# A change to a kernel

A Trainium2 kernel in Tile. Each change is traced through the code before it is run; then its result is given, and at the end why.

## The inputs

From the reference program:

~~~python
D_MODEL = 1024
BATCH = 1
SEQ = 1024
DEPTH = 1
N_Q_HEADS = 8
N_KV_HEADS = 2
HEAD_DIM = 64
WINDOW = 128
ATTN_BLOCK = WINDOW
ROPE_THETA = 10000.0
MLSTM_HEADS = 4
MLSTM_HEAD_DIM = 128
MLSTM_CHUNK = 64
CONV_WIDTH = 4
D_FF = -(-8 * D_MODEL // (3 * 256)) * 256
NORM_EPS = 1e-6
ATTN_Q_WIDTH = N_Q_HEADS * HEAD_DIM
ATTN_KV_WIDTH = N_KV_HEADS * HEAD_DIM
MLSTM_WIDTH = MLSTM_HEADS * MLSTM_HEAD_DIM
IN_SPLIT_SIZES = (ATTN_Q_WIDTH, ATTN_KV_WIDTH, ATTN_KV_WIDTH,
                  MLSTM_WIDTH, MLSTM_WIDTH, MLSTM_WIDTH, MLSTM_WIDTH,
                  MLSTM_HEADS, MLSTM_HEADS, D_MODEL, D_MODEL)
IN_WIDTH = sum(IN_SPLIT_SIZES)
RET_HEADS = 8
DSA_HEADS = 8
RET_WIDTH = RET_HEADS * HEAD_DIM
DSA_WIDTH = DSA_HEADS * HEAD_DIM
MIX_WIDTH = RET_WIDTH + DSA_WIDTH
IDX_HEADS = 8
IDX_DIM = 64
TOPK_MAX = 256
RET_CHUNK = 128
Q_BLOCK = 128
D_FF_2 = 2816
CONV_WIDTH_2 = 3
EPS = 1e-6
_drawn_inputs = setup_inputs
def setup_inputs(seed=0):
    out = dict(first_inputs(seed))
    for name, value in second_inputs(seed + 1).items():
        if name != "x":
            out[name + "_2"] = value
    return out
def setup_inputs(seed=0):
    import zlib
    import numpy as np
    out = dict(_drawn_inputs(seed))
    spreads = {}
    factors = {'conv_b': 8.0,
     'attn_sinks': 7.722,
     'mix_norm_post_2': 4.027,
     'ffn_norm_pre_2': 3.753,
     'ffn_norm_post_2': 5.511,
     'conv_b_2': 7.57}
    for name, (base, spread) in spreads.items():
        noise = np.random.default_rng([zlib.crc32(name.encode()), seed]).standard_normal(out[name].shape)
        drawn = base * np.exp(spread * noise) if base else spread * noise
        out[name] = __import__('jax').numpy.asarray(drawn.astype(out[name].dtype))
    for name, factor in factors.items():
        out[name] = (out[name] * factor).astype(out[name].dtype)
    return out
~~~

## The kernel

This version passes the check below. Parts that the changes do not touch are left out, as marked.

~~~python
import itertools
import math
from contextlib import ExitStack
import numpy as np
import concourse.bass as bass
from concourse import mybir
F32 = mybir.dt.float32
F32R = mybir.dt.float32r
BF16 = mybir.dt.bfloat16
I32 = mybir.dt.int32
AF = mybir.ActivationFunctionType
ALU = mybir.AluOpType
AX = mybir.AxisListType
P = 128
S = 1024
D = 1024
NT = S // P
KT = D // P
NF = 22
EPS = 1e-6
HALF = 512
# ... lines 22 to 50 left out
    def at(self, lag, fn, early=False):
# ... lines 52 to 55 left out
class Builder:
    def __init__(self, tc, I, out, dbg=None):
        self.tc, self.nc, self.I, self.out, self.dbg = tc, tc.nc, I, out, dbg or {}
    def pool(self, es, name, bufs=1, space=None):
        kw = dict(name=name, bufs=bufs, reuse_waits="tile")
        if space is not None:
            kw["space"] = space
        return es.enter_context(self.tc.tile_pool(**kw))
    def setup(self, es):
        nc = self.nc
        self.big = self.pool(es, "big", 3)
        self.wp = self.pool(es, "wp")
        self.cp = self.pool(es, "cp")
        self.rows = self.pool(es, "rows", 3)
        self.psp = es.enter_context(self.tc.tile_pool(name="psp", bufs=8, space=bass.MemoryType.PSUM))
        self.dram = es.enter_context(self.tc.tile_pool(name="dram", bufs=1, space=bass.MemoryType.DRAM))
        self.ident = self.cp.tile([P, P], F32, name="ident")
        nc.sync.dma_start(self.ident, self.I["ident"])
        self.cols = self.cp.tile([P, NCOLS], F32, name="cols")
        nc.sync.dma_start(self.cols, self.I["cols"])
        self.ones = self.cp.tile([P, P], F32, name="ones")
        nc.vector.memset(self.ones, 1.0)
        self.ccol = self.cp.tile([P, KT], F32, name="ccol")
        nc.sync.dma_start(self.ccol, self.I["c"])
        self.mhalf = self.cp.tile([P, 8], F32, name="mhalf")
        nc.vector.memset(self.mhalf, -0.5)
        self.zeros = self.cp.tile([P, 8], F32, name="zeros")
        nc.vector.memset(self.zeros, 0.0)
    def ps(self):
        return self.psp.tile([P, 512], F32, tag="pa", bufs=3, name="pa")
    def pd(self):
        return self.psp.tile([P, 512], F32, tag="pd", bufs=4, name="pd")
    def bigtile(self, shape, dt):
        return self.big.tile(shape, dt, tag="big", name="big")
    def mm3(self, ps, lh, ll, rh, rl, start, stop):
        mm = self.nc.tensor.matmul
        mm(ps, lh, rh, start=start, stop=False)
        mm(ps, lh, rl, start=False, stop=False)
        mm(ps, ll, rh, start=False, stop=stop)
    def row(self, src):
        t = self.rows.tile([P, D], F32, tag="row", name="row")
        self.nc.sync.dma_start(t, src.partition_broadcast(P))
        return t
    def rstd(self, pool, ssum, n, width, eps=EPS):
        nc = self.nc
        v = pool.tile([P, width], F32, tag="rs_v", bufs=8, name="rs_v")
        nc.vector.tensor_scalar(v, ssum, 1.0 / n, eps, op0=ALU.mult, op1=ALU.add)
        r = pool.tile([P, width], F32, tag="rs_r", bufs=8, name="rs_r")
        nc.gpsimd.tensor_tensor(out=r, in0=v, in1=self.mhalf[:, :width], op=ALU.pow)
        return r
    def transpose_split(self, x, tbl, big, kt0, nkt):
        nc = self.nc
        for g in range(0, nkt, 4):
            ps = self.ps()
            for k in range(4):
                nc.tensor.transpose(ps[:, k * P : (k + 1) * P], x[:, (g + k) * P : (g + k + 1) * P], self.ident)
            src = ps.rearrange("p (k t) -> p k t", k=4)
            hi, lo = (big[:, i, kt0 + g : kt0 + g + 4, tbl * P : (tbl + 1) * P] for i in range(2))
            nc.scalar.activation(hi, src, AF.Copy)
            nc.vector.tensor_sub(lo, src, hi.bitcast(F32))
    def dense(self, pool, bigs, held, w0, names, x_src, x_mid, x_dst, rows, rows2, conv, ahead=None):
        nc = self.nc
        steps = Steps()
        W = {("o", i): w for i, w in enumerate(w0)}
        src = lambda kind, i: self.I["wu"][UNITS[names.get(kind, kind)] + i]
        grow, arow, shift = rows
        mid, nxt = [], []
        def fetch(kind, i, lags, **kw):
            W[kind, i] = self.weights_later(steps, src(kind, i), lags, **kw)
        def after(lag, fn):
            steps.at(math.ceil(lag), fn, early=lag != int(lag))
        def run(slots):
            for slot in slots:
                steps.run(early=True)
                slot()
# ... lines 131 to 137 stand in the diff
            junk = pool.tile([P, D], BF16, tag="junk", bufs=1, name="junk")
            nc.scalar.activation(junk[:, : x.shape[1]], x, AF.Square, accum_out=ss)
        def column(tag, width=1):
            return pool.tile([P, width], F32, tag=tag, bufs=8, name=tag)
        def residual(tb, y, r, xin, dst, row, shift, lags):
            ss = column("ss")
            def add():
                x = xin()
                nc.vector.scalar_tensor_tensor(x, y, r, x, op0=ALU.mult, op1=ALU.add)
                nc.sync.dma_start(dst[tb * P : (tb + 1) * P, :], x)
                if row is not None:
                    square(x, ss)
                    after(lags[1], lambda: scale(x, self.rstd(pool, ss, D, 1)))
            def scale(x, r2):
                def apply():
                    nc.vector.scalar_tensor_tensor(y, x, r2, row, op0=ALU.mult, op1=ALU.mult)
                    if shift is not None:
                        nc.gpsimd.tensor_tensor(out=y, in0=y, in1=shift, op=ALU.add)
                after(lags[2], apply)
            after(lags[0], add)
        def turn(x, tb, dst):
            if tb % 4 == 0:
                dst.append(self.bigtile([P, 2, KT, HALF], F32R))
            self.transpose_split(x[:, tb, :], tb % 4, dst[-1], 0, KT)
        mix = self.bigtile([P, NT, D], F32)
        sss = pool.tile([P, NT, 4], F32, name="mss")
        def part(u, tb, ps):
            c = slice(u * 256, (u + 1) * 256)
            nc.vector.tensor_mul(mix[:, tb, c], ps[:, :256], grow[:, c])
            square(ps[:, :256], sss[:, tb, u : u + 1])
        def proj(u, tb):
            def slot():
                part(u, tb, self.tok_major(bigs, tb, *W["o", u], 256))
                if u == 3:
                    xin = load(tb, x_src)
                    ss = column("ss")
                    nc.vector.reduce_sum(ss, sss[:, tb, :], axis=AX.X)
                    residual(tb, mix[:, tb, :], self.rstd(pool, ss, D, 1), lambda: xin, x_mid, arow, shift, (1, 1, 0.5))
                    if tb == 3:
                        for i in range(4):
                            after(2 * i + 0.5, lambda t=i: turn(mix, t, mid))
                    if tb == 7:
                        for i in range(4):
                            after((i if shift is None else 2 * i) + 0.5, lambda t=4 + i: turn(mix, t, mid))
            return slot
        def hid_tile(shape):
            return pool.tile(shape, F32R, tag="hid", bufs=3 if conv else 4, name="hid")
        for tb, ps in held.items():
            part(0, tb, ps)
        first = [tb for tb in (5, 6, 7, 0, 1, 2, 3, 4) if tb not in held] if held else list(range(NT))
        slots = [(0, tb) for tb in first] + [(1, tb) for tb in range(NT)]
        slots += [(2, 0), (2, 1), (3, 0), (3, 1)] + [(u, tb) for tb in range(2, NT) for u in (2, 3)]
        calls = {(1, 0): lambda: fetch("o", 2, (1, 2, 3, 4)), (1, 5): lambda: fetch("o", 3, (3, 3, 4, 4)),
                 (3, 1): lambda: fetch("gu", 0, (4, 5, 6, 7), dst=hid_tile), (2, 6): lambda: fetch("gu", 1, (4, 5, 6, 7))}
        if ("o", 1) not in W:
            calls[0, 0] = lambda: fetch("o", 1, range(4, 8))
        run([(lambda s=s: (calls.get(s, int)(), proj(*s)())) for s in slots])
        hidden, acc = {}, []
        rows2 = rows2()
        def gate_up(f):
            w = W["gu", f]
            prev, pss, cs = [None, None], {}, {}
            def convolve(h, j, ps):
                col = j * NF + f
                wc = [self.cols[:, C_CONV2W + i * 2 * NF + col : C_CONV2W + i * 2 * NF + col + 1] for i in range(3)]
                bc = self.cols[:, C_CONV2B + col : C_CONV2B + col + 1]
                raw = pool.tile([P, 2 + HALF], F32, tag=f"raw{j}", bufs=2, name="craw")
                if h == 0:
                    nc.gpsimd.memset(raw[:, 0:2], 0.0)
                else:
                    nc.gpsimd.tensor_copy(raw[:, 0:2], prev[j][:, HALF : HALF + 2])
                prev[j] = raw
                nc.scalar.activation(raw[:, 2:], ps, AF.Copy)
                cv = cs[j] = pool.tile([P, HALF], F32, tag=f"cv{j}", bufs=2, name="cv")
                nc.scalar.activation(cv, ps, AF.Identity, scale=wc[2], bias=bc)
                nc.vector.scalar_tensor_tensor(cv, raw[:, 1 : 1 + HALF], wc[1], cv, op0=ALU.mult, op1=ALU.add)
                nc.vector.scalar_tensor_tensor(cv, raw[:, 0:HALF], wc[0], cv, op0=ALU.mult, op1=ALU.add)
            def product(h):
# ... lines 216 to 218 left out
                g, u = (cs[0], cs[1]) if conv else (pss[0], pss[1])
# ... lines 220 to 223 left out
                nc.gpsimd.tensor_tensor(out=lo, in0=sg, in1=hi.bitcast(F32), op=ALU.subtract)
            def slot(h, j, half):
# ... lines 226 to 230 left out
                if half:
                    if conv:
# ... lines 233 to 236 left out
        def down(gs, tb, c):
            if not acc:
                acc.append(self.bigtile([P, NT, D], F32))
# ... lines 240 to 242 left out
            for n, f in enumerate(fs):
                w = W["dn", f // 2]
                cw = slice(f % 2 * D + c * 512, f % 2 * D + (c + 1) * 512)
# ... lines 246 to 249 left out
            else:
                nc.vector.tensor_add(a, a, ps)
        def both(gs, tb):
            for c in range(2):
                down(gs, tb, c)
        def finish(tb, xin, row):
            a = acc[0][:, tb, :]
            ss = column("ss")
            square(a, ss)
            def scale():
                r = self.rstd(pool, ss, D, 1)
                nc.gpsimd.tensor_tensor(out=a, in0=a, in1=rows2[0], op=ALU.mult)
                residual(tb, a, r, xin, x_dst, row, None, (1, 1, 1))
            after(1, scale)
        def units(seq, nxt_unit):
            for i, (kind, n) in enumerate(seq):
                slots = gate_up(n) if kind == "gu" else [lambda tb=tb: both((n,), tb) for tb in range(NT)]
                if (kind, n) != ("gu", 0):
                    fetch(*(seq + [nxt_unit])[i + 1], range(4, 8))
                run(slots)
        seq, ready = [], 0
        G = NF // 2
        for g in range(G - 1 if ahead is None else G - 2):
            n = min(NF, 2 * g + 3)
            seq += [("gu", f) for f in range(ready, n)] + [("dn", g)]
            ready = n
        seq += [("gu", f) for f in range(ready, NF)]
        if not conv:
            a, b = gate_up(0), gate_up(1)
            run(a[:4] + b[:4] + a[4:])
            fetch("gu", 2, range(4))
            run(b[4:])
            seq = seq[2:]
        units(seq, ("dn", G - 1 if ahead is None else G - 2))
        if ahead is None:
            g = G - 1
            xs = self.bigtile([P, NT, D], F32)
            for tb in range(NT):
                nc.sync.dma_start(xs[:, tb, :], x_mid[tb * P : (tb + 1) * P, :])
            halves = [slice(c * 512, (c + 1) * 512) for c in range(2)]
            ready = []
            def store(tb, y, r, parts):
                x = xs[:, tb, :]
                for h in parts:
                    nc.vector.scalar_tensor_tensor(x[:, h], y[:, h], r, x[:, h], op0=ALU.mult, op1=ALU.add)
                    nc.sync.dma_start(x_dst[tb * P : (tb + 1) * P, h], x[:, h])
            def slot(tb):
                ss, st = column("ss2", 2), column("ss")
                y = pool.tile([P, D], F32, tag="xin", bufs=2, name="yout")
                for c, h in enumerate(halves):
                    down((g,), tb, c)
                    a = acc[0][:, tb, h]
                    square(a, ss[:, c : c + 1])
                    nc.gpsimd.tensor_tensor(out=y[:, h], in0=a, in1=rows2[0][:, h], op=ALU.mult)
                if ready:
                    store(*ready.pop(), [slice(0, D)])
                nc.vector.tensor_add(st, ss[:, 0:1], ss[:, 1:2])
                ready.append((tb, y, self.rstd(pool, st, D, 1)))
            run([lambda tb=tb: slot(tb) for tb in range(NT)])
            store(*ready.pop(), halves)
            return None, None
        g = (G - 2, G - 1)
        (unit, then), fn = ahead
        def end(tb):
            xin = []
            steps.at(1, lambda: xin.append(load(tb, x_mid)), early=True)
            finish(tb, lambda: xin[0], rows2[1])
            after(5.5, lambda: turn(acc[0], tb, nxt))
        def merged(tb, c):
            down(g, tb, c)
            if c:
                end(tb)
# ... lines 322 to 337 stand in the diff
    def column_sums(self, acc):
        pss = [self.pd() for _ in range(2)]
        for k in range(KT):
            self.nc.tensor.matmul(pss[k // 4][:, k % 4 * P : (k % 4 + 1) * P], acc[:, k * P : (k + 1) * P], self.ones, start=True, stop=True)
        return pss
    def ada_rest(self, j):
        nc = self.nc
        tile = lambda: self.rows.tile([P, D], F32, tag="row", name="row")
        g = (R_GPOSTM, None, R_GPREF, R_GPOSTF)[j]
        c0 = D * (2 + j)
        acc = tile()
        nc.gpsimd.memset(acc, 0.0)
        nc.sync.dma_start(acc[0:1, :], self.I["b_ada"][:, c0 : c0 + D])
        raws = []
        for k in range(KT + 1):
            if k < KT:
                raws.append(tile())
                nc.sync.dma_start(raws[k], self.I["w_ada"][k * P : (k + 1) * P, c0 : c0 + D])
            if k:
                nc.vector.scalar_tensor_tensor(acc, raws[k - 1], self.ccol[:, k - 1 : k], acc, op0=ALU.mult, op1=ALU.add)
                yield
        if g is not None:
            gv = tile()
            nc.sync.dma_start(gv[0:1, :], self.I["rowvecs"][g : g + 1, :])
        for c in range(2):
            cs = slice(c * 512, (c + 1) * 512)
            ps = self.pd()
            nc.tensor.matmul(ps, self.ones, acc[:, cs], start=True, stop=True)
            if g is None:
                nc.vector.tensor_copy(acc[0:1, cs], ps[0:1, :])
            else:
                nc.vector.scalar_tensor_tensor(acc[0:1, cs], ps[0:1, :], 1.0 if j == 2 else 0.0, gv[0:1, cs], op0=ALU.add, op1=ALU.mult)
            yield
        nc.sync.dma_start(self.modrow[j : j + 1, :], acc[0:1, :])
    def first_norm(self, pool, gp):
        nc, I = self.nc, self.I
        xt = self.bigtile([P, KT, S], F32)
        stg = [self.bigtile([P, 4, 2048], F32) for _ in range(2)]
        acc = pool.tile([P, 2048], F32, name="ada_acc")
        ss = pool.tile([P, NT], F32, name="n1_ss")
        eps = pool.tile([P, 1], F32, name="n1_eps")
        nc.gpsimd.memset(eps, EPS)
        nc.gpsimd.memset(acc, 0.0)
        xs = []
        ada = lambda k: nc.sync.dma_start(stg[k // 4][:, k % 4, :], I["w_ada"][k * P : (k + 1) * P, 0:2048])
        for tb in range(NT):
            xin = pool.tile([P, D], F32, tag="xin", bufs=6, name="xin")
            nc.sync.dma_start(xin, I["x"][tb * P : (tb + 1) * P, :])
            xs.append(xin)
            if tb == 5:
                self.load_rope(gp)
                nc.sync.dma_start(acc[0:1, :], I["b_ada"][:, 0:2048])
            if tb >= 5:
                ada(tb - 5)
        for k in range(3, KT):
            ada(k)
        def stat(tb):
            junk = pool.tile([P, D], BF16, tag="junk", bufs=1, name="junk")
            m = ss[:, tb : tb + 1]
            nc.scalar.activation(junk, xs[tb], AF.Square, scale=D ** -0.5, accum_out=m)
            nc.gpsimd.tensor_tensor(out=m, in0=m, in1=eps, op=ALU.add)
            nc.gpsimd.tensor_tensor(out=m, in0=m, in1=self.mhalf[:, 0:1], op=ALU.pow)
        def scale(tb):
            nc.scalar.activation(xs[tb], xs[tb], AF.Copy, scale=ss[:, tb : tb + 1])
        def turn(tb):
            for g in range(2):
                ps = self.ps()
                for k in range(4):
                    kt = g * 4 + k
                    nc.tensor.transpose(ps[:, k * P : (k + 1) * P], xs[tb][:, kt * P : (kt + 1) * P], self.ident)
                nc.scalar.activation(xt[:, g * 4 : g * 4 + 4, tb * P : (tb + 1) * P], ps.rearrange("p (k t) -> p k t", k=4), AF.Copy)
        pipeline(NT, [stat, scale, turn])
        rope_rest = self.rope_tables(pool)
        halves = [slice(0, D), slice(D, 2 * D)]
        for k in range(KT):
            for c in halves if k == KT - 1 else (slice(0, 2 * D),):
                nc.vector.scalar_tensor_tensor(acc[:, c], stg[k // 4][:, k % 4, c], self.ccol[:, k : k + 1], acc[:, c], op0=ALU.mult, op1=ALU.add)
        ab = gp.tile([P, 2, KT], F32, name="n1_ab")
        for i in range(2):
            pss = self.column_sums(acc[:, halves[i]])
            for q, ps in enumerate(pss):
                c = slice(q * 4, q * 4 + 4)
                src = ps.rearrange("p (k t) -> p k t", k=4)[:, :, 0]
                if i == 0:
                    nc.vector.tensor_copy(ab[:, 1, c], src)
                else:
                    nc.vector.scalar_tensor_tensor(ab[:, 0, c], src, 1.0, self.cols[:, C_GPREM + q * 4 : C_GPREM + q * 4 + 4], op0=ALU.add, op1=ALU.mult)
        rope_rest()
        return xt, ab
    def modulate(self, xt, ab, big, h, k):
        nc = self.nc
        src = xt[:, k, h * HALF : (h + 1) * HALF]
        a, b = ab[:, 0, k : k + 1], ab[:, 1, k : k + 1]
        nc.vector.tensor_scalar(src, src, a, b, op0=ALU.mult, op1=ALU.add)
        hi = big[:, 0, k, :]
        nc.scalar.activation(hi, src, AF.Copy)
        return lambda: nc.vector.tensor_tensor(out=big[:, 1, k, :], in0=src, in1=hi.bitcast(F32), op=ALU.subtract)
    def tok_major(self, bigs, tb, wh, wl, n):
        big, tok = bigs[tb // 4], slice(tb % 4 * P, (tb % 4 + 1) * P)
        ps = self.pd()
        for k in range(KT):
            w = slice(k * n, (k + 1) * n)
            self.mm3(ps[:, :n], big[:, 0, k, tok], big[:, 1, k, tok], wh[:, w], wl[:, w], k == 0, k == KT - 1)
        return ps
    def weights_later(self, steps, src, lags, n=2048, lo_engine=None, dst=None):
        nc = self.nc
        raw = self.wp.tile([P, n], F32, tag="raw", bufs=1, name="raw")
        nc.sync.dma_start(raw, src)
        w = []
        m = n // len(lags)
        def piece(i):
            if i == 0:
                for tag in ("whi", "wlo"):
# ... lines 451 to 457 stand in the diff
    def t1k(self, name):
        return self.mx.tile([P, 256], F32, tag="t1k", bufs=self.rings[0], name=name)
    def t2k(self, name, dt=F32):
        return self.mx.tile([P, 512], dt, tag="t2k", bufs=self.rings[1], name=name)
    def rotate(self, src, heads, tb):
        nc = self.nc
        n = heads * 64
        cos, sin = self.cos[:, tb, :], self.sin[:, tb, :]
        a, b = self.t1k("ra")[:, :n], self.t1k("rb")[:, :n]
        sv, av, bv = (x.rearrange("p (h d) -> p h d", d=64) for x in (src, a, b))
        nc.vector.tensor_tensor(out=av, in0=sv, in1=cos[:, None, :].to_broadcast([P, heads, 64]), op=ALU.mult)
        for o, i in ((0, 32), (32, 0)):
            nc.vector.tensor_tensor(
                out=bv[:, :, o : o + 32], in0=sv[:, :, i : i + 32],
                in1=sin[:, None, o : o + 32].to_broadcast([P, heads, 32]), op=ALU.mult)
        nc.gpsimd.tensor_tensor(out=a, in0=a, in1=b, op=ALU.add)
        return a
    def split_keys(self, k, st):
        nc = self.nc
        v = st.rearrange("p (h v e d) -> p h v e d", h=2, v=2, e=2)
        kv = k.rearrange("p (h d) -> p h d", h=2)[:, :, None, :].to_broadcast([P, 2, 2, 64])
        nc.scalar.activation(v[:, :, 0], kv, AF.Copy)
        nc.gpsimd.tensor_tensor(out=v[:, :, 1], in0=kv, in1=v[:, :, 0].bitcast(F32), op=ALU.subtract)
    def stack_keys(self, st, dsts, tb, ps):
        nc = self.nc
        for i in range(4):
            nc.tensor.transpose(ps[:, i * P : (i + 1) * P], st[:, i * P : (i + 1) * P].bitcast(F32), self.ident)
        for h, dst in enumerate(dsts):
            nc.scalar.activation(
                dst[:, :, tb * P : (tb + 1) * P], ps[:, h * 256 : (h + 1) * 256].rearrange("p (v t) -> p v t", t=P), AF.Copy)
    def split_heads(self, src):
        nc = self.nc
        st = self.t2k("qs", F32R)
        v = st.rearrange("p (h v d) -> p h v d", h=4, v=2)
        sv = src.rearrange("p (h d) -> p h d", d=64)
        nc.scalar.activation(v[:, :, 0, :], sv, AF.Copy)
        nc.gpsimd.tensor_tensor(out=v[:, :, 1, :], in0=sv, in1=v[:, :, 0, :].bitcast(F32), op=ALU.subtract)
        return st
    def stack_heads(self, st, dst, dve=False):
        nc = self.nc
        ps = self.ps()
        for h in range(4):
            nc.tensor.transpose(ps[:, h * P : (h + 1) * P], st[:, h * P : (h + 1) * P].bitcast(F32), self.ident)
        if dve:
            nc.vector.tensor_copy(dst, ps)
        else:
            nc.scalar.activation(dst, ps, AF.Copy)
    def load_rope(self, pool):
        self.posi = pool.tile([P, NT], I32, name="posi")
        self.nc.sync.dma_start(self.posi, self.I["pos"])
        self.inv = pool.tile([P, 32], F32, name="inv")
        self.nc.sync.dma_start(self.inv, self.I["inv_freq"].partition_broadcast(P))
    def rope_tables(self, tmp):
        nc = self.nc
        pos = tmp.tile([P, NT], F32, name="posf")
        nc.vector.tensor_copy(pos, self.posi)
        inv = self.inv
        r = tmp.tile([P, NT, 32], F32, name="rang")
        k = tmp.tile([P, NT, 32], F32, name="rk")
        nc.vector.tensor_tensor(
            out=r, in0=pos[:, :, None].to_broadcast([P, NT, 32]), in1=inv[:, None, :].to_broadcast([P, NT, 32]), op=ALU.mult)
        for scale in (4096.0, 1.0):
            nc.vector.tensor_scalar(k, r, 1.0 / (2 * math.pi * scale), MAGIC, op0=ALU.mult, op1=ALU.add)
            nc.vector.tensor_scalar(k, k, MAGIC, None, op0=ALU.subtract)
            for piece in TWO_PI:
                nc.vector.scalar_tensor_tensor(r, k, -piece * scale, r, op0=ALU.mult, op1=ALU.add)
        cs = self.rows.tile([P, 2, NT, 64], F32, tag="row", name="cs1")
        cos, sin = cs[:, 0], cs[:, 1]
        lim = 3.1415925
        c = tmp.tile([P, NT, 32], F32, name="rc")
        nc.vector.tensor_scalar(c, r, math.pi / 2, None, op0=ALU.add)
        nc.vector.tensor_scalar(k, c, math.pi, -2 * math.pi, op0=ALU.is_gt, op1=ALU.mult)
# ... lines 530 to 549 left out
    def swa_unit(self, steps, g, kt, va):
        nc = self.nc
        sink, nsink = self.sinks[:, g * 4 : (g + 1) * 4], self.nsinks[:, g * 4 : (g + 1) * 4]
        def project(tb, ps):
# ... lines 554 to 562 left out
            def scores():
                keys = slice((tb + 1 - nk) * P, (tb + 1) * P)
                nm = self.mx.tile([P, 4], F32, tag="sw_nm", bufs=3, name="sw_nm")
                den = it["den"] = self.mx.tile([P, 4], F32, tag="sw_den", bufs=4, name="sw_den")
# ... lines 567 to 581 left out
                es = self.mx.tile([P, 4], F32, tag="sw_es", bufs=3, name="sw_es")
# ... lines 583 to 622 left out
    def mlstm_gates(self, gates, pool):
# ... lines 624 to 627 left out
        for kind, dst in enumerate((ig, f)):
# ... lines 629 to 644 left out
        nc.vector.scalar_tensor_tensor(f, f, 0.0, e, op0=ALU.min, op1=ALU.subtract)
# ... lines 646 to 691 left out
    def mlstm_units(self, pool, p):
# ... lines 693 to 697 left out
        def conv(w, j, h, ps):
            ft = w * 4 + 2 * p + j
            wc = [self.cols[:, C_CONVW + i * 8 + ft : C_CONVW + i * 8 + ft + 1] for i in range(4)]
            raw = self.mx.tile([P, 3 + HALF], F32, tag="craw", bufs=2, name="craw")
            if h == 0:
                nc.gpsimd.memset(raw[:, 0:3], 0.0)
            else:
                nc.gpsimd.tensor_copy(raw[:, 0:3], prev[w, j][:, HALF : HALF + 3])
            prev[w, j] = raw
            nc.scalar.activation(raw[:, 3:], ps, AF.Copy)
            cv = self.t2k("cv")
            nc.scalar.activation(cv, ps, AF.Identity, scale=wc[3], bias=self.cols[:, C_CONVB + ft : C_CONVB + ft + 1])
            for i in (2, 1, 0):
                nc.vector.scalar_tensor_tensor(cv, raw[:, i : i + HALF], wc[i], cv, op0=ALU.mult, op1=ALU.add)
# ... lines 712 to 722 left out
        return st, conv, values, ogate
    def mlstm_pair(self, steps, pool, p, st):
# ... lines 725 to 797 left out
        def finish(h, c):
# ... lines 799 to 803 left out
            for j in range(2):
                nc.vector.tensor_scalar(y[:, j * P : (j + 1) * P], num[:, c, j, 0:128], mv[:, c, j, 0:1], fac[:, c, j : j + 1],
                                        op0=ALU.subtract, op1=ALU.mult)
# ... lines 807 to 830 left out
    def merge_load(self, dst, src, k):
        nc = self.nc
        raw = self.rows.tile([P, S], F32, tag="row", name="yraw")
        nc.sync.dma_start(raw, src[:, k, :])
        nc.scalar.activation(dst[:, 0, k, :], raw, AF.Copy)
        nc.vector.tensor_sub(dst[:, 1, k, :], raw, dst[:, 0, k, :].bitcast(F32))
    def merge_unit(self, steps, out, u):
        nc = self.nc
        ts = {}
        def fetch(j, h):
            f, tok = 2 * u + j, slice(h * HALF, (h + 1) * HALF)
            ts[j, h] = []
            for b in range(2):
                tg = self.mx.tile([P, HALF], F32, tag=f"mtg{b}", bufs=3 - b, name="mtg")
                nc.sync.dma_start(tg, (self.tga, self.tgm)[b][:, f, tok])
                ts[j, h].append(tg)
        def part(j, h, b, ps):
            if (j, h) not in ts:
                fetch(j, h)
            tg, sm = ts[j, h][b], ts[j, h][0]
            nc.vector.scalar_tensor_tensor(tg, tg, 1.0, ps, op0=ALU.add, op1=ALU.mult)
            if b == 0:
                if (j, h) != (1, 1):
                    steps.at(1, lambda: fetch(j + (h == 1), 1 - h), early=True)
# ... lines 855 to 858 left out
            def split():
                hi = out[h][:, 0, f, :]
                nc.scalar.activation(hi, sm, AF.Copy, scale=0.5)
                nc.vector.scalar_tensor_tensor(out[h][:, 1, f, :], sm, 0.5, hi.bitcast(F32), op0=ALU.mult, op1=ALU.subtract)
# ... lines 863 to 865 left out
    def block1_mixer(self):
# ... lines 867 to 871 left out
        self.modrow = self.dram.tile([4, D], F32, name="modrow")
# ... lines 873 to 875 left out
        for p, gate in enumerate(("ga", "gm")):
# ... lines 877 to 889 left out
        with ExitStack() as es:
# ... lines 891 to 897 left out
            self.mx, self.rings = self.pool(es2, "mx1"), (6, 10)
# ... lines 899 to 913 left out
            for i in range(2 * KT):
# ... lines 915 to 918 left out
                if i == 6:
                    steps.now += 1
                    w2 = self.weights_later(steps, wu("qa", 0), (1, 2, 2, 3), lo_engine=nc.vector)
# ... lines 922 to 926 left out
                    pss = [self.pd() if h == 0 else self.psp.tile([P, 512], F32, tag="py", bufs=1, name="py") if q == 3 else self.ps() for q in range(4)]
# ... lines 928 to 938 left out
            for i, (name, u) in enumerate(seq):
# ... lines 940 to 953 left out
                elif name == "qa" or name[:4] == "pair" and u >= 2:
# ... lines 955 to 960 left out
                    else:
                        if u == 3:
                            p = int(name[4])
                            st, conv, values, ogate = self.mlstm_units(lambda: self.mls, p)
# ... lines 965 to 967 left out
                else:
                    if name[:4] == "pair":
                        fn, pace = (lambda j, h, ps: conv(u, j, h, ps)), 0.38
                    else:
                        if u == 0:
                            self.mlstm_pair(steps, self.mls, p, st)
                        if (name, u) == ("gm", 3):
                            assert not bg
                            es2.close()
                            self.mx, self.rings = self.pool(es2, "mg"), (0, 2)
                            ys = [self.bigtile([P, 2, 4, S], F32R), self.mx.tile([P, 2, 4, S], F32R, name="ysplit")]
# ... lines 979 to 994 left out
                if (name, u) == ("pair0", 3):
                    es2.close()
                    self.mx, self.rings = self.pool(es2, "mls"), (3, 10)
                    self.mls = self.mx
# ... lines 999 to 1008 left out
        nc, I = self.nc, self.I
# ... lines 1010 to 1030 left out
        nc, I = self.nc, self.I
# ... lines 1032 to 1079 left out
    def top_k(self, isc):
# ... lines 1081 to 1083 left out
        by_act = [i for i, tb in enumerate(tbs) if tb in TOPK_ACT]
        a0 = by_act[0]
        assert by_act == list(range(a0, n))
        tile = lambda name, dt=F32, w=n: self.mx.tile([P, w], dt, name=f"tk_{name}")
# ... lines 1088 to 1090 left out
        for i, tb in enumerate(tbs):
# ... lines 1092 to 1094 left out
        def count(f, i, op, out):
            w = (tbs[i] + 1) * P
            junk = self.mx.tile([P, S], BF16, tag="tk_junk", bufs=1, name="tk_junk")
            nc.vector.tensor_scalar(junk[:, :w], isc[tbs[i]], f[:, i : i + 1], 0.0, op0=op, op1=ALU.add, accum_out=out[:, i : i + 1])
        def signs(f, i):
            w = (tbs[i] + 1) * P
            junk = self.mx.tile([P, S], BF16, tag="tk_junka", bufs=1, name="tk_junka")
# ... lines 1102 to 1151 left out
        for i, tb in reversed(list(enumerate(tbs))):
# ... lines 1153 to 1169 left out
    def retention_units(self, steps, g):
# ... lines 1171 to 1176 left out
        gtab = self.mx.tile([P, 2, P], F32, tag="gtab", bufs=1, name="gtab")
# ... lines 1178 to 1213 left out
        def outputs(tb, gt, st):
# ... lines 1215 to 1240 left out
            ss = self.mx.tile([P, 4], F32, tag="rss", bufs=2, name="rss")
# ... lines 1242 to 1245 left out
            r = self.rstd(self.mx, ss, 16, 4, 4 * EPS)
# ... lines 1247 to 1263 left out
    def sparse_load(self, steps, k, qts, lags, dve=False):
        res = {}
        def load(tb, qt, lags):
            q, st = [], {}
            def fetch():
                q.append(self.rows.tile([P, 512], F32, tag="row", name="daq"))
                self.nc.sync.dma_start(q[0], self.aq[tb * P : (tb + 1) * P, :])
            def split(c):
                st[c] = self.split_heads(q[0][:, c * 256 : (c + 1) * 256])
            steps.at(lags[0], fetch)
# ... lines 1274 to 1276 left out
        for i, tb in enumerate((NT - 1 - k, k)):
# ... lines 1278 to 1280 left out
    def sparse_pair(self, steps, k, qts, sring, pring, isc, out):
# ... lines 1282 to 1285 left out
        def head(h):
            s = next(sring)
            den = self.mx.tile([P, 2], F32, tag="dden", bufs=4, name="dden")
            o = 0
            for i, tb in enumerate(tbs):
                n = (tb + 1) * P
                nm = None
                for c0, cn in self.chunks(n):
# ... lines 1294 to 1296 left out
                    mx = self.mx.tile([P, 1], F32, tag="dmx", bufs=8, name="dmx")
                    nc.vector.tensor_tensor_reduce(
                        out=s[:, o + c0 : o + c0 + cn], in0=ps[:, :cn], in1=isc[tb][:, c0 : c0 + cn], scale=-0.125,
                        scalar=-NEG if nm is None else nm, op0=ALU.add, op1=ALU.min, accum_out=mx)
                    nm = mx
# ... lines 1302 to 1307 left out
        def scale(s, den):
            nc.vector.reciprocal(den, den)
            o = 0
            for i, tb in enumerate(tbs):
# ... lines 1312 to 1314 left out
        def turn(h, s):
            pt = pts[h] = next(pring)
            for c, c0 in enumerate(range(0, NT + 1, 4)):
# ... lines 1318 to 1326 left out
        def values(j):
            if j == 0:
                for tb in tbs:
                    pos[tb] = self.psp.tile([P, 512], F32, tag="py", bufs=1, name="py") if tb == tbs[0] else self.pd()
# ... lines 1331 to 1337 left out
            if j == 3:
                for lag, tb in enumerate(tbs):
# ... lines 1340 to 1347 left out
    def block2_mixer(self, bigs, w):
# ... lines 1349 to 1351 left out
        with ExitStack() as es:
            pool = self.pool(es, "b2")
            self.mx, self.rings = self.pool(es, "mx2"), (9, 4)
# ... lines 1355 to 1379 left out
            for i, (name, g) in enumerate(units):
# ... lines 1381 to 1388 left out
                else:
                    if name == "rq":
                        ret = self.retention_units(steps, g)
                    fn = ret[name]
                nxt = units[i + 1] if i + 1 < len(units) else ("wout2", 0)
                w2 = self.weights_later(steps, wu(*nxt), range(m - 4, m))
                for tb in tbs:
                    if name == "aq" and tb == 3:
                        topk = self.top_k(isc)
                    if (name, g) == ("rg", 1) and tb == 2:
                        out = [self.bigtile([P, 2, KT, HALF], F32R)]
                        load = lambda k, lags: self.sparse_load(steps, k, [out[k // 2][:, i, k % 2 * 2 : k % 2 * 2 + 2, :] for i in range(2)], lags, k > 0)
                        qts = load(0, ((1, 2, 4, 3, 5), (2, 3, 5, 5, 7)))
                    steps.run(early=True)
                    if topk:
                        quota += TOPK_PACE.get((name, g), 1)
                        while quota >= 1:
                            next(topk, None)
                            quota -= 1
                    fn(tb, self.tok_major(bigs, tb, *w, 256))
                    steps.run()
                    steps.now += 1
                w = w2
            for _ in topk:
                pass
            sb = self.bigtile([P, 8 * S], F32)
            sring, pring = (itertools.cycle([sb[:, i * 1152 : (i + 1) * 1152] for i in r]) for r in (range(4), range(4, 7)))
            out.append(self.bigtile([P, 2, KT, HALF], F32R))
            def ret_part(i, eng):
                h, kt = divmod(i, 4)
                raw = self.rows.tile([P, HALF], F32, tag="row", name="rraw")
                nc.sync.dma_start(raw, self.ret[:, kt, h * HALF : (h + 1) * HALF])
                hi = out[h][:, 0, kt, :]
                nc.scalar.activation(hi, raw, AF.Copy)
                eng.tensor_tensor(out=out[h][:, 1, kt, :], in0=raw, in1=hi.bitcast(F32), op=ALU.subtract)
            for k in range(NT // 2):
                head = self.sparse_pair(steps, k, qts, sring, pring, isc, out)
                for h in range(8):
                    if h == 0 and k < NT // 2 - 1:
                        nxt = load(k + 1, ((0, 1, 3, 5, 7), (3, 4, 6, 8, 10)))
                    if (k, h) == (0, 2):
                        w2 = self.weights_later(steps, wu("wout2", 1), range(4, 8))
                    steps.run(early=True)
                    head(h)
                    steps.run()
                    if k and h in (0, 7):
                        ret_part(2 * k - 2 + h // 7, nc.gpsimd)
                    steps.now += 1
                qts = nxt
            for i in (6, 7):
                ret_part(i, nc.vector)
            held = {}
            while steps.due:
                steps.run(early=True)
                if len(held) < 3:
                    held[len(held)] = self.tok_major(out, len(held), *w, 256)
                steps.run()
                steps.now += 1
        return out, held, (w, w2)
    def run(self):
        I = self.I
        vec = lambda i: self.row(I["rowvecs"][i : i + 1, :])
        mod = lambda i: self.row(self.modrow[i : i + 1, :])
        with ExitStack() as es:
            self.setup(es)
            x1 = self.dram.tile([S, D], F32, name="x1_d")
            x2 = self.dram.tile([S, D], F32, name="x2_d")
            x3 = self.dram.tile([S, D], F32, name="x3_d")
            self.aq = self.dram.tile([S, 512], F32, name="aq_d")
            ET = mybir.EngineType
            es.enter_context(self.tc.manual_schedule(engines={ET.PE, ET.DVE, ET.Activation, ET.Pool}))
            bigs, w0 = self.block1_mixer()
            with ExitStack() as es2:
# ... lines 1462 to 1468 stand in the diff
                    self.sparse_queries(0)(tb, ps)
                bigs, w0 = self.dense(pool, bigs, {}, w0, {"o": "wout", "gu": "gu", "dn": "dn"}, I["x"], x1, x2, (mod(0), mod(2), mod(1)),
                                      lambda: (mod(3), vec(R_MPRE2)), False, ((("aq", 0), ("kx", 0)), queries))
            bigs, held, w0 = self.block2_mixer(bigs, w0)
            with ExitStack() as es2:
                pool = self.pool(es2, "of2")
                self.dense(pool, bigs, held, w0, {"o": "wout2", "gu": "gu2", "dn": "dn2"}, x2, x3, self.out,
                           (vec(R_MPOST2), vec(R_FPRE2), None), lambda: (vec(R_FPOST2), None), True)
INV_FREQ = (np.float64(10000.0) ** (-np.arange(32) / 32.0)).astype(np.float32)
def _unit(w, cols):
    w = w[:, cols]
    return np.ascontiguousarray(w.reshape(-1, P, w.shape[1]).transpose(1, 0, 2)).reshape(P, -1)
def _pairs(w, n, width=256):
    return [_unit(w, slice(i * width, (i + 1) * width)) for i in range(n)]
def _gate_up(g, u):
    return [_unit(np.concatenate([g[:, i * P : (i + 1) * P], u[:, i * P : (i + 1) * P]], 1), slice(None)) for i in range(NF)]
def _down(w):
    return [_unit(w[i * 256 : (i + 1) * 256], slice(None)) for i in range(NF // 2)]
def _unit_table():
    t, n = {}, 0
    for name, count in (("qa", 2), ("pair0", 4), ("pair1", 4), ("ga", 4), ("gm", 4), ("br", 4), ("wout", 4), ("gu", NF),
                        ("dn", NF // 2), ("kx", 1), ("iq", 2), ("aq", 2), ("rq", 2), ("rk", 2), ("rv", 2), ("rg", 2),
                        ("wout2", 4), ("gu2", NF), ("dn2", NF // 2)):
        t[name] = n
        n += count
    return t
UNITS = _unit_table()
def host_arrays(inp):
    a = {k: np.asarray(v) for k, v in inp.items()}
    f = np.float32
    groups = []
    def add(name, units):
        assert UNITS[name] == sum(len(g) for g in groups)
        groups.append(units)
    w = a["w_in"][0]
    add("qa", _pairs(w[:, 0:512], 2))
    for p in range(2):
        add(f"pair{p}", [_unit(w, slice(768 + j * 512 + p * 256, 768 + j * 512 + (p + 1) * 256)) for j in range(4)])
    add("ga", _pairs(w[:, 2824:3848], 4))
    add("gm", _pairs(w[:, 3848:4872], 4))
    wa, wm = a["w_branch_attn"][0], a["w_branch_mlstm"][0]
    add("br", [np.concatenate([x, y], 1) for x, y in zip(_pairs(wa, 4), _pairs(wm, 4))])
    add("wout", _pairs(a["w_out"][0], 4))
    add("gu", _gate_up(a["w_ffn_gate"][0], a["w_ffn_up"][0]))
    add("dn", _down(a["w_ffn_down"][0]))
    w2 = a["w_in_2"][0]
    kx = np.concatenate([w2[:, 3200:3264], w2[:, 2560:2624], w2[:, 3264:3272], w2[:, 2624:2688], np.zeros((D, 56), f)], 1)
    add("kx", [_unit(kx, slice(None))])
    add("iq", _pairs(w2[:, 2688:3200], 2))
    add("aq", _pairs(w2[:, 2048:2560], 2))
    for j, n in enumerate(("rq", "rk", "rv", "rg")):
        add(n, _pairs(w2[:, j * 512 : (j + 1) * 512], 2))
    add("wout2", _pairs(a["w_out_2"][0], 4))
    wup = a["w_up_2"][0]
    add("gu2", _gate_up(wup[:, : NF * P], wup[:, NF * P :]))
    add("dn2", _down(a["w_down_2"][0]))
    o = {}
    o["wu"] = np.stack([u for g in groups for u in g])
    o["wu0"] = _unit(np.concatenate([w[:, 512:768], w[:, 2816:2824]], 1), slice(None))
    o["x"] = a["x"][0]
    o["rowvecs"] = np.concatenate(
        [a["b_ada"][0].reshape(6, D)]
        + [a[k] for k in ("g_pre_mix", "g_post_mix", "g_pre_ffn", "g_post_ffn",
                          "mix_norm_pre_2", "mix_norm_post_2", "ffn_norm_pre_2", "ffn_norm_post_2")], 0)
    tocol = lambda v: np.ascontiguousarray(v.reshape(-1, P).T)
    o["cols"] = np.concatenate([tocol(a["conv_w_2"][0]), tocol(a["conv_b_2"][0]),
                                tocol(a["conv_w"][0]), tocol(a["conv_b"][0]), tocol(a["mlstm_norm_w"][0]), tocol(a["g_pre_mix"][0])], 1)
    o["c"] = np.ascontiguousarray(a["c"][0].reshape(KT, P).T)
    o["w_ada"], o["b_ada"] = a["w_ada"][0], a["b_ada"]
    o["pos"] = np.ascontiguousarray(a["positions"][0].reshape(NT, P).T)
    o["b_if"], o["sinks"] = a["b_if"], a["attn_sinks"]
    o["inv_freq"] = INV_FREQ[None]
# ... lines 1541 to 1563 left out
def kernel(**inputs):
# ... lines 1565 to 1572 left out
    out = nc.dram_tensor("out_0", (S, D), F32, kind="ExternalOutput").ap()
# ... lines 1574 to 1576 left out
    return r.results[0]["out_0"].reshape(1, S, D)
~~~

## The check

Each version is built for the chip and then run in the instruction-level simulator with its race detector on. The run must end, and the outputs must be finite and agree with the reference within bounds. A version can fail by a data race, a semaphore race, a deadlock, NaN or inf, wrong values, a read of memory that it has not written, or a refusal by the build. The simulator fills memory that was never written with NaN and refuses most reads of bytes that still belong to an earlier tile. Tile gives a tile its slot at its first write; tiles of one tag take their slots in the order in which the code first writes them, while other ready work may be reordered; a deadlock over slots is found when the kernel is built.

## Change 1, to the kernel above

~~~diff
--- before.py
+++ after.py
@@ -131,7 +131,7 @@
                 steps.run()
                 steps.now += 1
         def load(tb, x):
-            xin = pool.tile([P, D], F32, tag="xin", bufs=2, name="xin")
+            xin = pool.tile([P, D], F32, tag="xin", bufs=2 if conv else 3, name="xin")
             nc.sync.dma_start(xin, x[tb * P : (tb + 1) * P, :])
             return xin
         def square(x, ss):
@@ -322,16 +322,18 @@
         def second(tb):
             both(g[1:], tb)
             end(tb)
-        n = 5
+        n = 4
         slots = [lambda tb=tb: both(g[:1], tb) for tb in range(n, NT)]
         slots += [lambda tb=tb, c=c: merged(tb, c) for tb in range(n) for c in range(2)]
         lead = [lambda tb=tb: fn(tb, self.tok_major(nxt, tb, *W[unit], 256)) for tb in range(NT)]
-        for i, tb in enumerate(range(n, NT)):
-            slots += [lambda tb=tb: second(tb), lead[i]]
-        slots += lead[NT - n :]
-        k = NT - n + 2 * n
-        at = {0: lambda: fetch("dn", G - 1, (1, 2, 2, 3)), 4: lambda: fetch(*unit, (k - 4, k - 4, k - 3, k - 3)),
-              k + 3: lambda: fetch(*then, range(4, 8))}
+        k = len(slots)
+        slots += [lambda tb=tb: second(tb) for tb in range(n, NT)]
+        for i in range(3):
+            slots.insert(k + 2 + 2 * i, lead[i])
+        slots += lead[3:]
+        at = {0: lambda: fetch("dn", G - 1, (1, 2, 2, 3)),
+              5: lambda: fetch(*unit, (k - 5, k - 5, k - 4, k - 4), lo_engine=lambda i: nc.vector if i % 2 else nc.gpsimd),
+              k + 4: lambda: fetch(*then, range(4, 8))}
         run([(lambda i=i, s=s: (at.get(i, int)(), s())) for i, s in enumerate(slots)])
         assert not steps.due
         return nxt, W[then]
@@ -451,7 +453,8 @@
                     w.append(dst([P, n]) if dst else self.wp.tile([P, n], F32R, tag=tag, bufs=2, name=tag))
             c = slice(i * m, (i + 1) * m)
             nc.scalar.activation(w[0][:, c], raw[:, c], AF.Copy)
-            (lo_engine or nc.gpsimd).tensor_tensor(out=w[1][:, c], in0=raw[:, c], in1=w[0][:, c].bitcast(F32), op=ALU.subtract)
+            eng = lo_engine(i) if callable(lo_engine) else lo_engine or nc.gpsimd
+            eng.tensor_tensor(out=w[1][:, c], in0=raw[:, c], in1=w[0][:, c].bitcast(F32), op=ALU.subtract)
         for i, lag in enumerate(lags):
             steps.at(lag, lambda i=i: piece(i), early=True)
         return w
@@ -1462,7 +1465,7 @@
                 pool = self.pool(es2, "of1")
                 def queries(tb, ps):
                     if tb == 0:
-                        self.mx, self.rings = pool, (6, 0)
+                        self.mx, self.rings = pool, (5, 0)
                         cs = self.rows.tile([P, 2, NT, 64], F32, tag="row", name="cs2")
                         self.nc.sync.dma_start(cs, I["cossin2"])
                         self.cos, self.sin = cs[:, 0], cs[:, 1]
~~~

### Trace

1. The hunks in diff order.
- `load`: tag `xin` goes to three slots of [P, 1024] F32 (4 KiB per partition each) when `conv` is false.
- Tail of `dense`: `n` goes from 5 to 4, the slot list is rebuilt, and the fetch of `unit` moves to slot 5 with new lags and a callable `lo_engine`. Tags `whi`, `wlo`, `raw`, `big`, `xin`, `pd` and `row` are touched in time only.
- `weights_later`: the engine of the low-part subtraction is chosen per piece.
- `queries`: ring `t1k` in pool `of1` goes from six to five slots of 1 KiB.

2. The slot list by hand. `range(4, 8)` gives slots 0 to 3, `both((9,), tb)`. `merged` gives slots 4 to 11, two per block for tb 0 to 3. So `k = len(slots)` is 12, and four `second` entries follow. The inserts go in at 14, 16 and 18, which gives 12 second(4), 13 second(5), 14 lead0, 15 second(6), 16 lead1, 17 second(7), 18 lead2. The last insert meets a list of length 18 and so appends. Leads 3 to 7 take slots 19 to 23. Every tb occurs once per role, 24 slots in all.

3. Does each accumulation still cover both down groups? tb 4 to 7 get `g[:1]` at 0 to 3 and `g[1:]` at 12 to 17. tb 0 to 3 get both in `merged`, and `end` runs only after `c` is 1. The first use of `acc` was earlier, in `units`. The body of `down` is partly left out, but its callers pass the same kinds of tuple as before.

4. Is ("dn", 10) ready when read? Fetched at slot 0 with lags (1, 2, 2, 3) and `early=True`, its last piece is issued before slot 3's body. The first reader is `merged(0, 0)` at slot 4. ("dn", 9) came as `nxt_unit` in `units`. That closes the reads.

5. `unit` weights: fetched in slot 5 with lags 7, 7, 8, 8, so the pieces fall at 12, 12, 13, 13 early. `raw` has one slot, and its previous tile was last read at step 3, so the DMA can proceed. Piece 0 makes the third live `whi`/`wlo` pair, with `bufs=2`, so it takes the pair of ("dn", 9). That pair's last reader is `merged(3, 1)` at slot 11, issued on PE before piece 0. No later PE work is needed to release it, so no cycle arises. The first reader, lead0, runs at slot 14, and `w` was appended to at 12, so `*W[unit]` unpacks two tiles.

6. `then`: fetched at `k + 4` = 16, pieces at 20 to 23. The pair it takes is ("dn", 10)'s, last read by second(7) at slot 17. `raw` was last read at step 13. All pieces run by step 23, the final slot.

7. Do the transposes precede their leads, and does `assert not steps.due` hold? `after(5.5, ...)` becomes lag 6, early. Ends at slots 5, 7, 9, 11 turn at 11, 13, 15, 17. Ends at 12, 13, 15, 17 turn at 18, 19, 21, 23. Leads 0 to 7 sit at 14, 16, 18, 19, 20, 21, 22, 23. Closest is tb 7: turned early at step 23, before the body of slot 23. Its `apply` falls at 17+1+1+1+1 = 21, before that. tb 4 turns before 5, 6 and 7, so the second `nxt` tile is appended in order. Nothing is due past 23.

8. `big` has three slots: two `mid` tiles and `acc`. The `mid` readers are the gate/up units, all before this tail, so `nxt[0]` at step 11 and `nxt[1]` at 18 find released slots.

9. The `xin` ring. A block ending at slot s is loaded at s+1, read by the add at s+2 and by `apply` at s+4. The lives are tb 2: 10–13, tb 3: 12–15, tb 4: 13–16, tb 5: 14–17, tb 6: 16–19, tb 7: 18–21. Three overlap at slot 14. tb 5 takes tb 2's slot (done at 13), tb 6 takes tb 3's (15), tb 7 takes tb 4's (16). The overwrite of a slot whose store is still in flight is ordered by Tile. `yout`, which keeps `bufs=2` under this tag, runs only when `ahead is None`, and there `conv` is true, so the counts agree.

10. Can engine program order under `manual_schedule` close a circle? Piece 0 on ACT at step 12 waits for slot 11's matmuls, whose inputs precede it. Vector pieces at 12 and 13 need only the ACT high part issued just before them. None waits for something issued later.

11. Is the vector subtraction legal? `nc.vector if i % 2 else nc.gpsimd` gives Pool, DVE, Pool, DVE. Both inputs and the output are SBUF tiles over 128 partitions starting at 0, so the differing-quadrant hang of the Trainium skill's VectorE page does not arise. Weight pieces with `lo_engine=nc.vector` already write F32R this way. `nc` in the lambda is `dense`'s local. `callable(lo_engine)` also sees `nc.vector` from the mixer; an engine object with plain methods takes the `or` branch. Whether that object defines a call is not visible.

12. The `t1k` ring of five. `rotate` takes two, `ra` and `rb`; the body of `sparse_queries` is left out. If all accesses of a block's `ra` and `rb` are issued in that block's own slot, reuse across blocks waits only for work issued earlier, so five suffices unless one block holds more than five at once, which no printed line indicates.

13. Space. Net growth in `of1` is 4 − 1 = 3 KiB. Printed parts: `big` 96, `wp` 8.25 + 33, `rows` 12, constants about 2, `hid` 32, `xin` 12, `junk` 2, small columns about 1, `t1k` 5: about 203 KiB against roughly 208 on the Trainium skill's SBUF page. The product's tiles, in the left-out lines, come on top. For comparison, `of2` holds about 202 KiB of printed tiles (`hid` 24, `xin` 8, `raw` about 8, `cv` 8) plus its own product tiles, and it builds. The total cannot be formed; this stays the main doubt.

14. `rows`: `cs2` is first written at lead0, slot 14, next to the two tiles of `rows2`, three in all, matching `bufs=3`. PSUM tags are untouched, and leads take `pd` one at a time.

15. Weighing: every traced order closes. The riskiest new access is the `unit` write into ("dn", 9)'s slot at step 12, closed by `merged(3, 1)` at slot 11. The remaining risks are the SBUF total with unseen tiles and, less so, the shorter ring. The forecast is a pass, with a build refusal for space as the likeliest alternative.

Verdict before the run: it passes the check (chance of passing: 77 in 100).

### Result

The version passed the check.

## Why change 1 passed

A near version deadlocked:

~~~text
DeadlockException: Deadlock detected!
Tile raw_12450 (needed by I-12451, InstDMACopy from kernel.py::447) is waiting for a slot of tag 'raw' (without tag= or offset=, a tile's tag is its name) of pool 'wp' (bufs=1); all of that tag's slots are held by raw_12059.
Tile xin_11965 (needed by I-11966, InstDMACopy from kernel.py::135) is waiting for a slot of tag 'xin' (without tag= or offset=, a tile's tag is its name) of pool 'of1' (bufs=2); all of that tag's slots are held by xin_11884, xin_11933.
If the tiles on a line above must be live at the same time, raise bufs= for their tag or give some of them another tag.
  line 1577, in kernel: with tile.TileContext(nc) as tc:
~~~

From that version to this one:

~~~diff
--- before.py
+++ after.py
@@ -132,5 +132,5 @@
                 steps.now += 1
         def load(tb, x):
-            xin = pool.tile([P, D], F32, tag="xin", bufs=2, name="xin")
+            xin = pool.tile([P, D], F32, tag="xin", bufs=2 if conv else 3, name="xin")
             nc.sync.dma_start(xin, x[tb * P : (tb + 1) * P, :])
             return xin
@@ -1466,5 +1466,5 @@
                 def queries(tb, ps):
                     if tb == 0:
-                        self.mx, self.rings = pool, (6, 0)
+                        self.mx, self.rings = pool, (5, 0)
                         cs = self.rows.tile([P, 2, NT, 64], F32, tag="row", name="cs2")
                         self.nc.sync.dma_start(cs, I["cossin2"])
~~~

The weak place is the `xin` ring in the tail, where `end` is called in slots 5, 7, 9, 11, 12, 13, 15 and 17. An end in slot s loads `xin` at s+1, adds into it at s+2 and reads it last in `apply` at s+4. Blocks 3, 4 and 5 end in 11, 12 and 13, so three tiles are live at 14: 12–15, 13–16 and 14–17.

With two slots, block 5's load needs block 3's slot, which `apply` frees in step 15. Block 5's add is due in that step too. The end of slot 13 registers its `scale` before block 3's add registers its own, so in registration order (`Steps.run` is left out) the add precedes that `apply` on the vector queue, which `manual_schedule` keeps in program order. The add waits for the load, the load for the slot, the slot for the later `apply`.

The message matches: `xin_11965` waits on `xin_11884` and `xin_11933`, likely blocks 5, 3 and 4. The `raw` line is likely a consequence. `bufs=2 if conv else 3` gives block 5 the slot of block 2, free after step 13. Rule, from code and message: where the work that frees a load's slot and the load's first consumer are on one queue kept in program order, the freeing work must be issued before that consumer. With `n = 5`, ends 10, 12, 13 left three steps between a block and the next but one, so two slots sufficed.

On a chip. No chip run of this version is shown, and a pass in the simulator leaves that open.

The trace in hindsight. Step 9 decided it: its `xin` lives and slot hand-overs recount correctly, and each hand-over frees a slot before the next load. The step gives the overlap at slot 14; three tiles are also live at 13, 15 and 16, and never four. It did not ask what two slots would do, nor compare `add` with `apply` on the vector queue, and step 10 checked queue order only for the weight pieces. The result settles step 13's space doubt for the build. Steps 3, 12 and 13 leaned on left-out bodies, as they said; step 11 left open what `callable` makes of an engine object, and the run passed there.

To carry over. When a rescheduled tail brings block ends closer together, list each ring tile's load, first use and last use by step, and check that the last use freeing a slot is issued before the in-order consumer that waits for the new load.
